# Causal retention followed by sliding-window attention with sinks and RMS norm

A Trainium2 kernel in raw Bass, and a series of changes to it. Each change is traced through the code, then its result is given.

The kernel walks the 2048 tokens in four blocks of 512, and each block runs four retention heads and then a post section with sliding-window attention, gating and a final RMS norm. PE forms products of F32R high and low parts in the eight PSUM banks of `ps`; ACT copies out high parts and runs Exp, Silu and Square; DVE forms low parts, masks and reductions; Pool takes the inverse roots. Large scratch views such as `rot`, `smask`, `qt`, `probs` and `rdiag` share the SBUF buffer `ff`, and high and low parts such as `qhl` and `shl` share `fr`. Every engine runs its own instruction stream, and semaphores order them: `Count` declares how often each one rises per head and per post section, and `Place` turns a count within a section into the value to wait for.

## The inputs

The reference program's inputs, by name, type and shape:

~~~text
x: float32 [1, 2048, 1024]
ret_norm: float32 [1, 1024]
ret_w_in: float32 [1, 1024, 6144]
ret_w_out: float32 [1, 2048, 1024]
kv_norm: float32 [1024]
w_kv: float32 [1024, 256]
swa_norm: float32 [1, 1024]
swa_w_in: float32 [1, 1024, 2048]
swa_sinks: float32 [1, 16]
swa_w_out: float32 [1, 1024, 1024]
final_norm: float32 [1024]
~~~

## The kernel

This version passes the check below. Parts that the changes do not touch are left out, as marked.

~~~python
from contextlib import ExitStack
import numpy as np
import concourse.bass as bass
from concourse import mybir
F32 = mybir.dt.float32
F32R = mybir.dt.float32r
I32 = mybir.dt.int32
ALU = mybir.AluOpType
ACT = mybir.ActivationFunctionType
AX_X = mybir.AxisListType.X
P = 128
SEQ, D = 2048, 1024
BT = 512
BLOCKS = SEQ // BT
TT = BT // P
KT = D // P
HEADS, DK, DV = 4, 256, 512
RC = 256
SH, SKV, SD = 16, 2, 64
CH = 64
NCH = BT // CH
EPS = 1e-6
X_ORDER = (4, 5, 6, 7, 0, 1, 2, 3)
NEG = -1e30
CHUNK = 2048
HEAD_CHUNKS = 8
POST_CHUNKS = 14
KV, Q0, Q1, O0 = 0, 1, 5, 10
GATE_CHUNK = [3, 3, 4, 4, 7, 7, 8, 9]
HALF_CHUNKS = (8, 9)
STEP_CHUNK = {0: 6, 3: 7, 7: 8, 10: 9, 12: 10, 15: 11}
BLOCK_CHUNKS = HEADS * HEAD_CHUNKS + POST_CHUNKS
class Count:
    def __init__(self, sem, head=0, post=0, unit=1, credit=0):
        self.sem, self.head, self.post = sem, head, post
        self.unit, self.credit = unit, credit
        self.total = HEADS * head + post
class Place:
    def __init__(self, section, b=0, h=None):
        self.section, self.b, self.h = section, b, h
    def __call__(self, c, n):
# ... lines 42 to 51 left out
def build(nc, x, x_t, stream, rope_a, rope_b, mask, ident, ret_cols, gains, sinks, fnorm, out):
    with ExitStack() as ctx:
        def sb(name, shape, dt=F32):
            return ctx.enter_context(nc.sbuf_tensor(name, shape, dt))
        def count(name, **kw):
            return Count(ctx.enter_context(nc.semaphore(name)), **kw)
        ps = ctx.enter_context(nc.psum_tensor("ps", [P, 8, 512], F32))
# ... lines 59 to 62 left out
        split_w = nc.dram_tensor("split_w", [BLOCK_CHUNKS * P, 2, CHUNK], F32, kind="Internal").ap()
# ... lines 64 to 97 left out
        sd = sb("sd", [P, 2, 4])
        esum = sb("esum", [P, 2, 4])
        esk = sb("esk", [P, 2, 4])
        den = sb("den", [P, 4])
        rinv = sb("rinv", [P, 4])
        junk = sb("junk", [P, 16])
        fr = sb("fr", [P, 12288], F32R)
        qhl = [fr[:, i * 1024:(i + 1) * 1024].rearrange("p (d t) -> p d t", d=2) for i in range(2)]
        khl = [fr[:, 2048 + i * 1024:2048 + (i + 1) * 1024].rearrange("p (d t) -> p d t", d=2) for i in range(2)]
        shl = [fr[:, 2048 + i * 1024:2048 + (i + 1) * 1024].rearrange("p (c k q) -> p c k q", c=2, k=2) for i in range(2)]
        kthl = [fr[:, 4096 + i * 1024:4096 + (i + 1) * 1024].rearrange("p (t d) -> p t d", t=TT) for i in range(2)]
        vhl = [fr[:, 6144 + i * 2048:6144 + (i + 1) * 2048].rearrange("p (t e) -> p t e", t=TT) for i in range(2)]
        ythl = [fr[:, 6144 + i * 2048:6144 + (i + 1) * 2048].rearrange("p (e t) -> p e t", e=4) for i in range(2)]
        rhl = [fr[:, 10240 + i * 1024:10240 + (i + 1) * 1024].rearrange("p (d e) -> p d e", d=2) for i in range(2)]
        y2hl = [fr[:, i * 4096:(i + 1) * 4096].rearrange("p (k t) -> p k t", k=KT) for i in range(2)]
        pthl = [fr[:, 8192 + i * 1024:8192 + (i + 1) * 1024].rearrange("p (a c) -> p a c", a=2) for i in range(2)]
        ff = sb("ff", [P, 10240])
        rot = ff[:, 0:1024].rearrange("p (d t) -> p d t", d=2)
        sinp = ff[:, 1024:2048].rearrange("p (d t) -> p d t", d=2)
        on = ff[:, 0:2048].rearrange("p (t e) -> p t e", t=TT)
        sg = ff[:, 2048:4096].rearrange("p (t e) -> p t e", t=TT)
        krot = ff[:, 4096:5120].rearrange("p (d t) -> p d t", d=2)
        smask = ff[:, 5120:6144].rearrange("p (c k) -> p c k", c=2)
        qt = ff[:, 0:4096].rearrange("p (i n f c) -> p i n f c", i=2, n=NCH, f=4)
        sgt = ff[:, 4096:8192].rearrange("p (f t) -> p f t", f=KT)
        probs = ff[:, 8192:9216].rearrange("p (a j k) -> p a j k", a=2, j=4)
        rrow = cosa[:, 0, :]
        rdiag = ff[:, 8704:9216].rearrange("p (t k) -> p t k", t=TT)
        qrot = ff[:, 9216:9728]
        qsin = ff[:, 9728:10240]
        fn = ff[:, 9216:10240]
        xt = ff[:, 0:4096].rearrange("p (k t) -> p k t", k=KT)
# ... lines 130 to 169 left out
        k_hi = count("k_hi", head=1)
        k_lo = count("k_lo", head=1)
        v_mm = count("v_tile", head=3)
        v_hi = count("v_hi", head=4)
        v_lo = count("v_lo", head=4)
        kt_mm = count("k_transposed", head=1)
        kt_hi = count("kt_hi", head=1)
        kt_lo = count("kt_lo", head=1)
        s_mm = count("scores", head=2)
        s_masked = count("scores_masked", head=2)
        s_hi = count("s_hi", head=2)
        s_lo = count("s_lo", head=2)
        u_mm = count("state_update", head=2)
        a_new = count("state_new", head=2, credit=1)
        r_hi = count("r_hi", head=2)
        r_lo = count("r_lo", head=2)
        o_cross = count("o_cross_terms", head=1)
        o_mm = count("o_tile", head=4, credit=1)
        o_stat = count("o_stats", head=4)
# ... lines 189 to 244 left out
        INITS, CONSTS = 6, 4
        passed = ctx.enter_context(nc.semaphore("waits_passed"))
        block = ctx.enter_context(nc.Block())
        def chunk_view(c, kt):
            return [w[c % 2].rearrange("p (k n) -> p k n", k=kt) for w in (whi, wlo)]
# ... lines 250 to 261 left out
            def width(n):
                return CHUNK // 2 if n - HEADS * HEAD_CHUNKS in HALF_CHUNKS else CHUNK
            def raw_source(n):
                post = n - HEADS * HEAD_CHUNKS
                row = n - (post > HALF_CHUNKS[0])
                first = CHUNK // 2 if post == HALF_CHUNKS[1] else 0
                return stream[row * P:(row + 1) * P, first:first + width(n)]
            def store_chunk(n):
                sp.wait_ge(w_ready[n % 2].sem, 16 * (n // 2 + 1))
                sp.dma_start(split_w[n * P:(n + 1) * P, :, 0:width(n)],
                             whl[n % 2][:, :, 0:width(n)].bitcast(F32)).then_inc(w_stored[n % 2].sem, 16)
# ... lines 273 to 284 left out
            def load_split(at, c, src, width):
                sp.wait_ge(w_used.sem, at(w_used, c - 1))
                sp.dma_start(whl[c % 2][:, :, 0:width].bitcast(F32), src).then_inc(w_ready[c % 2].sem, 16)
# ... lines 288 to 306 left out
            def x_root(n):
                cols = slice(4, 16) if n else slice(0, 4)
                pool.wait_ge(xms_done.sem, n + 1)
                pool.tensor_tensor(xall[:, cols], xms[:, cols], mhalf[:, cols], ALU.pow).then_inc(xrstd_done.sem, 1)
            def h_root(at, n):
                pool.wait_ge(ms_done.sem, at(ms_done, n))
                pool.tensor_tensor(rstd[:, :], ms[:, :], mhalf[:, 0:4], ALU.pow).then_inc(rstd_done.sem, 1)
# ... lines 314 to 328 left out
            def o_root(at):
                pool.wait_ge(o_var.sem, at(o_var, 1))
                pool.tensor_tensor(ors[:, :], ov2[:, :], mhalf[:, 0:4], ALU.pow).then_inc(o_rstd.sem, 1)
# ... lines 332 to 359 left out
        def _(pe):
            def three(dst, lhs, rhs, start, stop):
                pe.matmul(dst, lhs[0], rhs[0], start=start, stop=False)
                pe.matmul(dst, lhs[0], rhs[1], start=False, stop=False)
                return pe.matmul(dst, lhs[1], rhs[0], start=False, stop=stop)
# ... lines 365 to 372 left out
            def w_wait(at, c):
                pe.wait_ge(w_ready[c % 2].sem, at(w_ready[c % 2], c // 2 + 1))
            def next_rms_row(at, bank):
                pe.wait_ge(xdiag_done.sem, at(xdiag_done, 1))
                for t in range(TT):
                    mm = pe.matmul(ps[:, bank, t * P:(t + 1) * P], rdiag[:, t, :], idt[:, :], start=True, stop=True)
                mm.then_inc(xrow_mm.sem, 1)
            def one_block(b, first, last):
                def one_head(h, begin=False):
# ... lines 382 to 411 left out
                            n = 2 * t + d
                            tr = pe.transpose(ps[:, 6 + n // 4, (n % 4) * P:(n % 4 + 1) * P],
                                              krot[:, d, t * P:(t + 1) * P], idt[:, :])
                    tr.then_inc(kt_mm.sem, 1)
                    pe.wait_ge(q_lo.sem, at(q_lo, 1))
                    pe.wait_ge(k_lo.sem, at(k_lo, 1))
                    for c in range(2):
                        for k in range(2):
                            for d in range(2):
                                key, qry = slice((2 * c + k) * P, (2 * c + k + 1) * P), slice(c * RC, (c + 1) * RC)
                                mm = three(ps[:, 4 + c, k * RC:(k + 1) * RC], [v[:, d, key] for v in khl],
                                           [v[:, d, qry] for v in qhl], d == 0, d == 1)
                        mm.then_inc(s_mm.sem, 1)
                    w_wait(at, 4 - 1)
                    for t in range(TT):
                        mm = over_tokens(t, t, 3, DV, xs, 4, 4, False, True)
                        mm.then_inc(v_mm.sem if t < 3 else w_used.sem, 1)
                    def update(c, times=1):
                        for d in range(2):
                            for k in range(2):
# ... lines 432 to 436 left out
                        mm.then_inc(u_mm.sem, times)
                    def cross(t):
                        for d in range(2):
                            mm = three(ps[:, 4 + t, :], [v[:, d, t * P:(t + 1) * P] for v in qhl],
                                       [v[:, d, :] for v in rhl], d == 0, False)
                        return mm
                    def inner(t, alone=False):
                        c = t // 2
                        for k in range(t % 2 + 1):
                            mm = three(ps[:, 4 + t, :], [v[:, c, k, (t % 2) * P:(t % 2 + 1) * P] for v in shl],
                                       [v[:, 2 * c + k, :] for v in vhl], alone and k == 0, k == t % 2)
                        mm.then_inc(o_mm.sem, 1)
                    pe.wait_ge(kt_lo.sem, at(kt_lo, 1))
                    pe.wait_ge(v_lo.sem, at(v_lo, 2))
                    update(0, 2 if last else 1)
                    pe.wait_ge(r_lo.sem, at(r_lo, 1))
                    pe.wait_ge(s_lo.sem, at(s_lo, 2))
                    if not first:
                        cross(0)
# ... lines 456 to 465 left out
                    def transpose_y(t):
                        pe.wait_ge(y_done.sem, at(y_done, t + 1))
                        for e in range(4):
                            tr = pe.transpose(ps[:, 4 + t, e * P:(e + 1) * P], on[:, t, e * P:(e + 1) * P], idt[:, :])
                        tr.then_inc(yt_mm.sem, 1)
# ... lines 471 to 521 left out
                def transpose_q(i, t):
                    pe.wait_ge(q2_rot.sem, at(q2_rot, 2 * (4 * i + t + 1)))
                    for f in range(4):
                        tr = pe.transpose(ps[:, (4 if i == 0 else 0) + t, f * P:(f + 1) * P],
                                          qrot[:, f * P:(f + 1) * P], idt[:, :])
                    tr.then_inc(q2_tr.sem, 1)
# ... lines 528 to 563 left out
                        pe.wait_ge(rrow_done.sem, at(rrow_done, 1))
                    gate_half(f, 0)
                    gate_half(f, 1)
                    if f == 0:
                        transpose_q(0, 3)
                def scores(s):
                    i, n = divmod(s, NCH)
                    if n == 0:
                        pe.wait_ge(q2_out.sem, at(q2_out, 4 * (i + 1)))
                    if s >= 2:
                        pe.wait_ge(e_done.sem, at(e_done, s - 1))
                    step = 6 if n % 2 else 5
                    for r in range(2):
                        mm = pe.matmul(ps[:, 4 + s % 2, r * 256:(r + 1) * 256],
                                       qt[:, i, n, 2 * r:2 * r + 2, :].rearrange("p f c -> p (f c)"),
                                       kwin[:, :, n // 2:n // 2 + step + 1:step, :], start=True, stop=True)
                    mm.then_inc(qk.sem, 1)
                def transpose_p(s):
                    pe.wait_ge(p_done.sem, at(p_done, s + 1))
                    if s >= 1:
                        pe.wait_ge(pt_lo.sem, at(pt_lo, s))
                    for j in range(4):
                        tr = pe.transpose(ps[:, 6, j * P:(j + 1) * P], probs[:, s % 2, j, :], idt[:, :])
                    tr.then_inc(p_tr.sem, 1)
                def values(s):
                    n = s % NCH
                    pe.wait_ge(pt_lo.sem, at(pt_lo, s + 1))
                    if s >= 1:
                        pe.wait_ge(y2.sem, at(y2, 2 * s))
                    if s == 0:
                        pe.wait_ge(v_win.sem, at(v_win, 2))
                    three(ps[:, 7, :], [vwin[:, w, n % 2, n // 2, :] for w in range(2)],
                          [v[:, s % 2, :] for v in pthl], True, True).then_inc(pv.sem, 1)
                def window_out(n, half, t):
                    w = chunk_view(2 * half + n, 4)
                    for k in range(4):
                        mm = three(ps[:, 4 * n + t, :], [v[:, 4 * half + k, t * P:(t + 1) * P] for v in y2hl],
                                   [v[:, k, :] for v in w], half == 0 and k == 0, half == 1 and k == 3)
                    if t == 3:
                        mm.then_inc(w_used.sem, 1)
                    elif half == 1:
                        mm.then_inc(o2_mm.sem, 1)
                def filler(s):
                    if s == 0:
                        w_wait(at, Q1)
                    if s < 2:
                        pe.wait_ge(g2_scaled.sem, at(g2_scaled, 2 * s + 2))
                        query_tile(1, 0, 2 * s)
                        query_tile(1, 0, 2 * s + 1)
                    elif s < 6:
                        if s == 2:
                            w_wait(at, Q1 + 2 - 1)
                        query_tile(1, 1, s - 2)
                    elif s < 14:
                        f, half = divmod(s - 6 + 8, 2)
                        if half == 0:
                            pe.wait_ge(q2_out.sem, at(q2_out, f + 1))
                        gate_half(f, half)
                    else:
                        if s == 14:
                            w_wait(at, O0)
                            pe.wait_ge(y2_lo.sem, at(y2_lo, 4))
                        pe.wait_ge(g2_scaled.sem, at(g2_scaled, s - 14 + 5))
                        window_out(0, 0, s - 14)
                for s in range(16 + 2):
                    if s < 16:
                        scores(s)
                    if 4 <= s < 8:
                        transpose_q(1, s - 4)
                    if s >= 16:
                        filler(s)
                    if s >= 2:
                        values(s - 2)
                    if 1 <= s < 17:
                        transpose_p(s - 1)
                    if s < 16:
                        filler(s)
                w_wait(at, O0 + 2 - 1)
                pe.wait_ge(e_done.sem, at(e_done, 16))
                for t in range(TT):
                    if t == 2:
                        pe.wait_ge(pt_lo.sem, at(pt_lo, 16))
                    if t == 3:
                        pe.wait_ge(y2.sem, at(y2, 32))
                    window_out(1, 0, t)
# ... lines 649 to 661 left out
        def _(act):
            def square_sums(at, final):
                for t in range(TT):
                    if final:
                        act.wait_ge(h2_add.sem, at(h2_add, 5 + t))
                    act.activation(squares[:, t, :], hres[:, t, :], ACT.Square, accum_out=ssq[:, t:t + 1]).then_inc(sq_sum.sem, 1)
            def load_xt(i, blk):
                act.dma_start(xt[:, 4 * i:4 * i + 4, :],
                              x_t[bass.ds(blk * P, P), i * 4 * BT:(i + 1) * 4 * BT].rearrange("p (k t) -> p k t", k=4)
                              ).then_inc(xt_loaded[i].sem, 16)
            def load_ropes(blk):
                act.dma_start(cosa[:, :, :], rope_a[bass.ds(blk * P, P), :].rearrange("p (a t) -> p a t", a=2)).then_inc(ropes_loaded.sem, 16)
                act.dma_start(cosb[:, :, :], rope_b[bass.ds(blk * P, P), :].rearrange("p (a t) -> p a t", a=2)).then_inc(ropes_loaded.sem, 16)
            def load_x(blk):
                act.dma_start(hres[:, :, :], x[bass.ds(blk * BT, BT), :].rearrange("(t p) d -> p t d", p=P)).then_inc(x_loaded.sem, 16)
            def next_hi(at, half):
                act.wait_ge(xt_loaded[half].sem, at(xt_loaded[half], 1))
                for k in range(4 * half, 4 * half + 4):
                    act.activation(xhi[:, k, :], xt[:, k, :], ACT.Copy, scale=gain[:, 0, k:k + 1]).then_inc(x_hi.sem, 1)
            def load_rows(blk):
                act.dma_start(xtok, x[blk * BT:(blk + 1) * BT, :].rearrange("(t p) d -> p t d", p=P)).then_inc(xtok_loaded.sem, 16)
            def row_squares(blk):
                act.wait_ge(xtok_loaded.sem, 16 * blk)
                for t in range(TT):
                    ins = act.activation(xtok[:, t, :], xtok[:, t, :], ACT.Square, accum_out=xssq[:, 4 * blk + t:4 * blk + t + 1])
                ins.then_inc(xsq_sum.sem, 1)
            load_xt(1, 0)
            load_xt(0, 0)
            load_x(0)
            load_ropes(0)
            act.wait_ge(gain_loaded.sem, 16)
            next_hi(Place("start"), 1)
            next_hi(Place("start"), 0)
            act.wait_ge(x_loaded.sem, 16)
            for t in range(TT):
                ins = act.activation(squares[:, t, :], hres[:, t, :], ACT.Square, accum_out=xssq[:, t:t + 1])
            ins.then_inc(xsq_sum.sem, 1)
            act.wait_ge(consts.sem, 16 * CONSTS)
            act.wait_ge(inits.sem, INITS)
            def store_out(blk):
                for t in range(TT):
                    act.wait_ge(fin.sem, Place("post", blk)(fin, t + 1))
                    act.dma_start(out[bass.ds(blk * BT + t * P, P), :], hres[:, t, :]).then_inc(out_stored.sem, 16)
            def one_block(b, first, last):
                def one_head(h, seam=False):
                    at = Place("head", b, h)
                    col = lambda n: rcol[:, bass.ds(h * 16 + n, 1)]
                    st = state[:, bass.ds(h * (2 * DV), 2 * DV)]
                    act.wait_ge(o_mm.sem, at(o_mm, 0))
                    act.wait_ge(rope_rot.sem, at(rope_rot, 2))
                    act.activation(qhl[0], rot, ACT.Copy).then_inc(q_hi.sem, 1)
                    act.wait_ge(rope_rot.sem, at(rope_rot, 4))
                    act.activation(khl[0], krot, ACT.Copy).then_inc(k_hi.sem, 1)
                    if first and h == 0:
                        act.wait_ge(xrow_mm.sem, 1)
                        load_rows(1)
                    act.wait_ge(a_new.sem, at(a_new, 0))
                    act.sem_inc(passed, 1)
                    act.activation(rhl[0].rearrange("p d e -> p (d e)"), st, ACT.Copy, scale=col(12)).then_inc(r_hi.sem, 1)
                    act.wait_ge(kt_mm.sem, at(kt_mm, 1))
                    act.activation(kthl[0].rearrange("p t d -> p (t d)"), ps[:, 6:8, :].rearrange("p a c -> p (a c)"),
                                   ACT.Copy).then_inc(kt_hi.sem, 1)
                    act.wait_ge(s_mm.sem, at(s_mm, 2))
                    for c in range(2):
                        act.wait_ge(s_masked.sem, at(s_masked, c + 1))
                        act.activation(shl[0][:, c].rearrange("p k q -> p (k q)"), smask[:, c, :], ACT.Copy).then_inc(s_hi.sem, 1)
                    if seam:
                        store_out(b - 1)
                    act.wait_ge(vcol_done.sem, at(vcol_done, 0))
                    for t in range(TT):
                        if t < 3:
                            act.wait_ge(v_mm.sem, at(v_mm, t + 1))
                        else:
                            act.wait_ge(w_used.sem, at(w_used, 4))
                        act.sem_inc(passed, 1)
                        act.activation(vhl[0][:, t, :], ps[:, t, :], ACT.Copy, scale=vcol[:, h, t:t + 1]).then_inc(v_hi.sem, 1)
                    act.wait_ge(a_new.sem, at(a_new, 1))
                    act.wait_ge(o_cross.sem, at(o_cross, 1))
                    act.sem_inc(passed, 1)
                    act.activation(rhl[0].rearrange("p d e -> p (d e)"), st, ACT.Copy, scale=col(12)).then_inc(r_hi.sem, 1)
                    if seam:
                        act.wait_ge(out_stored.sem, Place("post", b - 1)(out_stored, 4))
                        load_x(b)
                    if first and h < BLOCKS - 1:
                        row_squares(h + 1)
                        if h + 2 < BLOCKS:
                            act.wait_ge(xsq_sum.sem, h + 2)
                            load_rows(h + 2)
                    def yt_to_hi(t):
                        act.wait_ge(yt_mm.sem, at(yt_mm, t + 1))
                        act.activation(ythl[0][:, :, t * P:(t + 1) * P], ps[:, 4 + t, :].rearrange("p (e c) -> p e c", e=4),
                                       ACT.Copy).then_inc(yt_hi.sem, 1)
                    act.wait_ge(o_bias.sem, at(o_bias, 1))
                    for t in range(TT):
                        act.activation(on[:, t, :], ps[:, 4 + t, :], ACT.Identity, scale=oscale[:, t:t + 1],
                                       bias=obias[:, t:t + 1]).then_inc(o_norm.sem, 1)
                    for t in range(TT):
                        if t < 3:
# ... lines 760 to 774 left out
                for k in range(KT):
                    act.wait_ge(ht_done.sem, at(ht_done, k + 1))
                    act.activation(xhi[:, k, :], ps[:, k, :], ACT.Copy).then_inc(x_hi.sem, 1)
                square_sums(at, False)
                act.activation(kwin[:, :, 5, :], kwin[:, :, 9, :], ACT.Copy).then_inc(k_carry.sem, 1)
                act.wait_ge(k_parts.sem, at(k_parts, 2))
                act.wait_ge(v_carry.sem, at(v_carry, 1))
                for t in range(TT):
                    act.activation(vwin[:, 0, 1, t, :], ps[:, t, P:2 * P], ACT.Copy, scale=rstd[:, t:t + 1]).then_inc(v2_hi.sem, 1)
                act.wait_ge(k_tr.sem, at(k_tr, 1))
                act.wait_ge(k_carry.sem, at(k_carry, 1))
                for g in range(SKV):
                    rows = slice(g * SD, (g + 1) * SD)
                    for odd in range(2):
                        act.activation(kwin[rows, g, 6 * odd:6 * odd + 4, :],
                                       ps[rows, 0, :].rearrange("p (t o c) -> p t o c", t=TT, o=2)[:, :, odd, :],
                                       ACT.Copy).then_inc(k_win.sem, 1)
                act.wait_ge(rrow_mm.sem, at(rrow_mm, 1))
                act.activation(rrow, ps[:, 1, :], ACT.Copy).then_inc(rrow_done.sem, 1)
                def store_q(i, t):
                    act.wait_ge(q2_tr.sem, at(q2_tr, 4 * i + t + 1))
                    act.activation(qt[:, i, 2 * t:2 * t + 2, :, :],
                                   ps[:, (4 if i == 0 else 0) + t, :].rearrange("p (f n c) -> p n f c", f=4, n=2),
                                   ACT.Copy, scale=SD ** -0.5).then_inc(q2_out.sem, 1)
                def gate_silu(f):
                    act.wait_ge(g2_scaled.sem, at(g2_scaled, f + 1))
                    act.activation(sgt[:, f, :], sgt[:, f, :], ACT.Silu).then_inc(g2_silu.sem, 1)
# ... lines 802 to 804 left out
                    gate_silu(f)
                def split_y(f):
                    act.activation(y2hl[0][:, f, :], sgt[:, f, :], ACT.Copy).then_inc(y2_hi.sem, 1)
                for s in range(18):
                    if s < 16:
                        act.wait_ge(nm_done.sem, at(nm_done, s + 1))
                        if s >= 2:
                            act.wait_ge(p_tr.sem, at(p_tr, s - 1))
                        for j in range(4):
                            act.activation(probs[:, s % 2, j, :], ps[:, 4 + s % 2, j * P:(j + 1) * P], ACT.Exp, bias=nm[:, s % 2, j:j + 1],
                                           accum_out=esum[:, s % 2, j:j + 1])
                        act.wait_ge(sd_done.sem, at(sd_done, s + 1))
                        act.activation(esk[:, s % 2, :], sd[:, s % 2, :], ACT.Exp).then_inc(e_done.sem, 1)
                    if 4 <= s < 8:
                        store_q(1, s - 4)
                    if s >= 1 and s < 17:
                        act.wait_ge(p_tr.sem, at(p_tr, s))
                        if s >= 3:
                            act.wait_ge(pv.sem, at(pv, s - 2))
                        act.activation(pthl[0][:, (s - 1) % 2, :], ps[:, 6, :], ACT.Copy).then_inc(pt_hi.sem, 1)
                    if s == 16:
                        for f in range(4, 8):
# ... lines 827 to 856 left out
        def _(dve):
            def less_hi(dst, src, hi, c):
                return dve.tensor_tensor(dst, src, hi.bitcast(F32), ALU.subtract).then_inc(c.sem, 1)
            def scaled_less_hi(dst, src, scale, hi, c):
                return dve.scalar_tensor_tensor(dst, src, scale, hi.bitcast(F32), ALU.mult, ALU.subtract).then_inc(c.sem, 1)
            def mean_square(at, n, squares):
                dve.wait_ge(sq_sum.sem, at(sq_sum, squares))
                dve.tensor_scalar(ms[:, :], ssq[:, :], 1.0 / D, EPS, ALU.mult, ALU.add).then_inc(ms_done.sem, 1)
            def spread(root, c):
                dve.tensor_tensor(rdiag, ones[:, :].unsqueeze(1).broadcast_to([P, TT, P]),
                                  root[:, :].unsqueeze(2).broadcast_to([P, TT, P]), ALU.mult).then_inc(c.sem, 1)
            def next_root(at, blk):
                dve.tensor_copy(xrstd[:, :], xall[:, bass.ds(blk * 4, 4)]).then_inc(vcol_step.sem, 1)
                dve.wait_ge(vcol_step.sem, at(vcol_step, 1))
                dve.tensor_tensor(vcol[:, :, :], rcol[:, :].rearrange("p (h c) -> p h c", h=HEADS)[:, :, 0:4],
                                  xrstd[:, :].unsqueeze(1).broadcast_to([P, HEADS, 4]), ALU.mult).then_inc(vcol_done.sem, 1)
                spread(xrstd, xdiag_done)
            def scale_ropes(at, bank):
                dve.wait_ge(ropes_loaded.sem, at(ropes_loaded, 2))
                dve.wait_ge(xrow_mm.sem, at(xrow_mm, 1))
                dve.tensor_tensor(cosa[:, :, :], cosa[:, :, :], ps[:, bank:bank + 1, :].broadcast_to([P, 2, BT]),
                                  ALU.mult).then_inc(ropes_scaled.sem, 1)
            def next_lo(at, first, n):
                k = X_ORDER[n]
                dve.wait_ge(x_hi.sem, at(x_hi, first + n + 1))
                scaled_less_hi(xlo[:, k, :], xt[:, k, :], gain[:, 0, k:k + 1], xhi[:, k, :], x_lo)
            def split_chunk(n):
                dve.wait_ge(w_hi.sem, n + 1)
                if chunk_gain(n) is None:
                    ins = dve.tensor_tensor(wlo[n % 2], raw[n % 2][:, :], whi[n % 2].bitcast(F32), ALU.subtract)
                else:
                    norm, first_kt, kts, width = chunk_gain(n)
                    lo, hi, src = [v[:, 0:width].rearrange("p (k n) -> p k n", k=kts) for v in (wlo[n % 2], whi[n % 2], raw[n % 2])]
                    for k in range(kts):
                        ins = dve.scalar_tensor_tensor(lo[:, k, :], src[:, k, :], gain[:, norm, first_kt + k:first_kt + k + 1],
                                                       hi[:, k, :].bitcast(F32), ALU.mult, ALU.subtract)
                ins.then_inc(w_ready[n % 2].sem, 16)
# ... lines 894 to 907 left out
            def norm_tile(blk, t, roots):
                dve.wait_ge(rstd_done.sem, Place("post", blk)(rstd_done, roots))
                dve.scalar_tensor_tensor(hres[:, t, :], hres[:, t, :], rstd[:, t:t + 1], fn[:, :],
                                         ALU.mult, ALU.mult).then_inc(fin.sem, 1)
            def final_norm(blk):
                dve.wait_ge(fn_loaded.sem, Place("post", blk)(fn_loaded, 1))
                for t in range(TT):
                    norm_tile(blk, t, 2)
            def one_block(b, first, last):
                def one_head(h, seam=False):
# ... lines 918 to 924 left out
                    def rope(n, dst):
                        both = [P, 2, BT]
                        dve.tensor_tensor(rot, ps[:, 2 * n:2 * n + 2, :], cosa[:, 0:1, :].broadcast_to(both), ALU.mult).then_inc(rope_mul.sem, 1)
                        dve.tensor_tensor(sinp, ps[:, 2 * n:2 * n + 2, :], cosa[:, 1:2, :].broadcast_to(both), ALU.mult).then_inc(rope_mul.sem, 1)
                        dve.wait_ge(rope_mul.sem, at(rope_mul, 2 * n + 2))
                        dve.tensor_tensor(dst[:, 0, :], rot[:, 0, :], sinp[:, 1, :], ALU.subtract).then_inc(rope_rot.sem, 1)
                        dve.tensor_tensor(dst[:, 1, :], rot[:, 1, :], sinp[:, 0, :], ALU.add).then_inc(rope_rot.sem, 1)
                    dve.wait_ge(ropes_scaled.sem, at(ropes_scaled, 0))
                    dve.wait_ge(w_used.sem, at(w_used, 1))
# ... lines 934 to 947 left out
                    if first:
                        split_chunk(n0 + 3)
                    if seam:
                        final_norm(b - 1)
                    dve.wait_ge(kt_hi.sem, at(kt_hi, 1))
                    less_hi(kthl[1].rearrange("p t d -> p (t d)"), ps[:, 6:8, :].rearrange("p a c -> p (a c)"),
                            kthl[0].rearrange("p t d -> p (t d)"), kt_lo)
                    for c in range(2):
                        dve.wait_ge(s_mm.sem, at(s_mm, c + 1))
                        dve.tensor_tensor(smask[:, c, :], ps[:, 4 + c, :], tri[:, :], ALU.mult).then_inc(s_masked.sem, 1)
                    for c in range(2):
                        dve.wait_ge(s_masked.sem, at(s_masked, c + 1))
                        dve.wait_ge(s_hi.sem, at(s_hi, c + 1))
                        less_hi(shl[1][:, c].rearrange("p k q -> p (k q)"), smask[:, c, :],
                                shl[0][:, c].rearrange("p k q -> p (k q)"), s_lo)
                    if first:
                        split_chunk(n0 + 4)
                    for t in range(TT):
                        dve.wait_ge(v_hi.sem, at(v_hi, t + 1))
                        scaled_less_hi(vhl[1][:, t, :], ps[:, t, :], vcol[:, h, t:t + 1], vhl[0][:, t, :], v_lo)
                    def state_update(c, times=1):
                        dve.wait_ge(u_mm.sem, at(u_mm, c + 1))
                        dve.wait_ge(r_lo.sem, at(r_lo, c + 1))
                        dve.scalar_tensor_tensor(st, st, col(12), ps[:, 2 * c:2 * c + 2, :].rearrange("p d e -> p (d e)"),
                                                 ALU.mult, ALU.add).then_inc(a_new.sem, times)
                    def statistics(t):
                        dve.wait_ge(o_mm.sem, at(o_mm, t + 1))
# ... lines 975 to 990 left out
                    dve.wait_ge(o_mv.sem, at(o_mv, 4))
                    dve.tensor_tensor(ov[:, :], mv[:, :, 1], col(4, 4), ALU.mult).then_inc(o_var1.sem, 1)
                    dve.wait_ge(o_var1.sem, at(o_var1, 1))
                    dve.tensor_scalar(ov2[:, :], ov[:, :], EPS, None, ALU.add).then_inc(o_var.sem, 1)
                    dve.wait_ge(o_rstd.sem, at(o_rstd, 1))
                    dve.tensor_tensor(oscale[:, :], ors[:, :], col(8, 4), ALU.mult).then_inc(o_scale.sem, 1)
                    dve.wait_ge(o_scale.sem, at(o_scale, 1))
                    dve.scalar_tensor_tensor(obias[:, :], mv[:, :, 0], -1.0, oscale[:, :], ALU.mult, ALU.mult).then_inc(o_bias.sem, 1)
                    def gate_y(t):
                        dve.wait_ge(o_norm.sem, at(o_norm, t + 1))
                        dve.wait_ge(g_silu.sem, at(g_silu, t + 1))
                        dve.tensor_tensor(on[:, t, :], on[:, t, :], sg[:, t, :], ALU.mult).then_inc(y_done.sem, 1)
                    def split_yt(t):
                        dve.wait_ge(yt_hi.sem, at(yt_hi, t + 1))
                        less_hi(ythl[1][:, :, t * P:(t + 1) * P], ps[:, 4 + t, :].rearrange("p (e c) -> p e c", e=4),
                                ythl[0][:, :, t * P:(t + 1) * P], yt_lo)
# ... lines 1007 to 1076 left out
                dve.tensor_copy(vwin[0:SD, :, 0], vwin[0:SD, :, 1].bitcast(F32)).then_inc(v_win.sem, 1)
                dve.tensor_copy(vwin[SD:P, :, 0, 1:4, :], vwin[SD:P, :, 1, 0:3, :].bitcast(F32)).then_inc(v_win.sem, 1)
                def rope_q(i, t):
                    m = 4 * i + t
# ... lines 1081 to 1094 left out
                    for dst, a in ((r, 0), (q, 1)):
                        dve.tensor_tensor(dst.rearrange("p (g c) -> p g c", c=32), src,
                                          cosb[:, a, t * 32:(t + 1) * 32].unsqueeze(1).broadcast_to([P, 16, 32]),
                                          ALU.mult).then_inc(q2_parts.sem, 1)
                    dve.wait_ge(q2_parts.sem, at(q2_parts, 2 * m + 2))
                    r, q = halves(r, 8), halves(q, 8)
                    dve.tensor_tensor(r[:, :, 0, :], r[:, :, 0, :], q[:, :, 1, :], ALU.subtract).then_inc(q2_rot.sem, 1)
                    dve.tensor_tensor(r[:, :, 1, :], r[:, :, 1, :], q[:, :, 0, :], ALU.add).then_inc(q2_rot.sem, 1)
                def scale_gate(f):
                    if f in (0, 2, 4):
                        dve.wait_ge(g2_mm.sem, at(g2_mm, f // 2 + 1))
                    else:
                        dve.wait_ge(w_used.sem, at(w_used, GATE_CHUNK[f] + 1))
                    dve.tensor_tensor(sgt[:, f, :], ps[:, f % 4, :], rrow, ALU.mult).then_inc(g2_scaled.sem, 1)
                for t in range(TT):
                    if first and t == 1:
                        split_chunk(n0 + 3)
                    rope_q(0, t)
                dve.wait_ge(rrow_done.sem, at(rrow_done, 1))
                if first:
                    split_chunk(n0 + 4)
                for f in range(4):
                    if first and f == 2:
                        split_chunk(n0 + Q1)
                    scale_gate(f)
                def row_max(s):
                    i, n = divmod(s, NCH)
                    src = ps[:, 4 + s % 2, :].rearrange("p (j k) -> p j k", j=4)
                    dve.wait_ge(qk.sem, at(qk, s + 1))
                    if n == 0:
                        dve.wait_ge(nprev_set.sem, at(nprev_set, 0))
                        dve.tensor_scalar(src[:, :, CH:2 * CH], src[:, :, CH:2 * CH], nprev[:, 0:1], None, ALU.add).then_inc(qk_masked.sem, 1)
                        dve.wait_ge(qk_masked.sem, at(qk_masked, i + 1))
                    if s >= 1:
                        dve.wait_ge(mxs_done.sem, at(mxs_done, s))
                        dve.wait_ge(sd_done.sem, at(sd_done, s))
                    dve.tensor_reduce(mx[:, :], src, AX_X, ALU.max).then_inc(mx_done.sem, 1)
                    dve.wait_ge(mx_done.sem, at(mx_done, s + 1))
                    dve.tensor_tensor(mxs[:, :], mx[:, :], sink[:, i, :], ALU.max).then_inc(mxs_done.sem, 1)
                    dve.wait_ge(mxs_done.sem, at(mxs_done, s + 1))
                    dve.tensor_scalar(nm[:, s % 2, :], mxs[:, :], -1.0, None, ALU.mult).then_inc(nm_done.sem, 1)
                    dve.tensor_tensor(sd[:, s % 2, :], sink[:, i, :], mxs[:, :], ALU.subtract).then_inc(sd_done.sem, 1)
                def probabilities(s):
                    dve.wait_ge(e_done.sem, at(e_done, s + 1))
                    if s >= 1:
                        dve.wait_ge(p_done.sem, at(p_done, s))
                    dve.tensor_tensor(den[:, :], esum[:, s % 2, :], esk[:, s % 2, :], ALU.add).then_inc(den_done.sem, 1)
                    dve.wait_ge(den_done.sem, at(den_done, s + 1))
                    dve.reciprocal(rinv[:, :], den[:, :]).then_inc(rinv_done.sem, 1)
                    dve.wait_ge(rinv_done.sem, at(rinv_done, s + 1))
                    dve.tensor_tensor(probs[:, s % 2], probs[:, s % 2], rinv[:, :].unsqueeze(2).broadcast_to([P, 4, P]), ALU.mult).then_inc(p_done.sem, 1)
                def split_pt(s):
                    dve.wait_ge(pt_hi.sem, at(pt_hi, s + 1))
                    less_hi(pthl[1][:, s % 2, :], ps[:, 6, :], pthl[0][:, s % 2, :], pt_lo)
                def gate(s):
                    i, n = divmod(s, NCH)
                    dve.wait_ge(pv.sem, at(pv, s + 1))
                    for g in range(SKV):
# ... lines 1153 to 1155 left out
                        if i == 0:
                            dve.tensor_tensor(to, o, to, ALU.mult).then_inc(y2.sem, 1)
                        else:
                            dve.tensor_copy(to, o).then_inc(y2.sem, 1)
                def split_y(f):
                    dve.wait_ge(y2_hi.sem, at(y2_hi, f + 1))
                    less_hi(y2hl[1][:, f, :], sgt[:, f, :], y2hl[0][:, f, :], y2_lo)
# ... lines 1163 to 1217 left out
                    def mean_square_of(t):
                        dve.wait_ge(sq_sum.sem, at(sq_sum, 5 + t))
                        dve.tensor_scalar(ms[:, t:t + 1], ssq[:, t:t + 1], 1.0 / D, EPS, ALU.mult, ALU.add).then_inc(ms_done.sem, 1)
# ... lines 1221 to 1238 left out
    def rope(dim):
        inv = (1.0 / (np.float32(10000.0) ** (np.arange(0, dim, 2, dtype=np.float32) / np.float32(dim)))).astype(np.float32)
        ang = (np.arange(SEQ, dtype=np.float32)[:, None] * inv[None, :]).astype(np.float32)
        return np.cos(ang), np.sin(ang)
# ... lines 1243 to 1289 left out
def kernel(**inputs):
# ... lines 1291 to 1296 left out
    aps = {k: nc.dram_tensor(f"in_{k}", list(v.shape), F32, kind="ExternalInput").ap() for k, v in arrays.items()}
    res = nc.dram_tensor("out_0", [SEQ, D], F32, kind="ExternalOutput").ap()
# ... lines 1299 to 1302 left out
~~~

## The check

Each version is built for the chip and then run in the instruction-level simulator with its race detector on. The run must end, and the outputs must be finite and agree with the reference within bounds. A version can fail by a data race (a PSUM bank conflict among them), a semaphore race, a deadlock, NaN or inf, wrong values, a read of memory that it has not written, or a refusal by the build. The simulator fills memory that was never written with NaN and refuses most reads of bytes that still belong to an earlier tile.

## Change 1, to the kernel above

This one passes the check and is taken as given; a later change starts from it.

~~~diff
--- before.py
+++ after.py
@@ -570,13 +570,15 @@
                     i, n = divmod(s, NCH)
                     if n == 0:
                         pe.wait_ge(q2_out.sem, at(q2_out, 4 * (i + 1)))
-                    if s >= 2:
-                        pe.wait_ge(e_done.sem, at(e_done, s - 1))
+                    if s >= 1:
+                        pe.wait_ge(e_done.sem, at(e_done, s))
                     step = 6 if n % 2 else 5
                     for r in range(2):
-                        mm = pe.matmul(ps[:, 4 + s % 2, r * 256:(r + 1) * 256],
-                                       qt[:, i, n, 2 * r:2 * r + 2, :].rearrange("p f c -> p (f c)"),
-                                       kwin[:, :, n // 2:n // 2 + step + 1:step, :], start=True, stop=True)
+                        for g in range(SKV):
+                            rows, at_r = slice(g * SD, (g + 1) * SD), (s % 2) * 256 + r * P
+                            mm = pe.matmul(ps[:, 4 + g, at_r:at_r + P],
+                                           qt[rows, i, n, 2 * r:2 * r + 2, :].rearrange("p f c -> p (f c)"),
+                                           kwin[rows, g, n // 2:n // 2 + step + 1:step, :], start=True, stop=True)
                     mm.then_inc(qk.sem, 1)
                 def transpose_p(s):
                     pe.wait_ge(p_done.sem, at(p_done, s + 1))
@@ -626,16 +628,16 @@
                         pe.wait_ge(g2_scaled.sem, at(g2_scaled, s - 14 + 5))
                         window_out(0, 0, s - 14)
                 for s in range(16 + 2):
-                    if s < 16:
-                        scores(s)
-                    if 4 <= s < 8:
-                        transpose_q(1, s - 4)
                     if s >= 16:
                         filler(s)
                     if s >= 2:
                         values(s - 2)
                     if 1 <= s < 17:
                         transpose_p(s - 1)
+                    if s < 16:
+                        scores(s)
+                    if 4 <= s < 8:
+                        transpose_q(1, s - 4)
                     if s < 16:
                         filler(s)
                 w_wait(at, O0 + 2 - 1)
@@ -811,7 +813,7 @@
                         if s >= 2:
                             act.wait_ge(p_tr.sem, at(p_tr, s - 1))
                         for j in range(4):
-                            act.activation(probs[:, s % 2, j, :], ps[:, 4 + s % 2, j * P:(j + 1) * P], ACT.Exp, bias=nm[:, s % 2, j:j + 1],
+                            act.activation(probs[:, s % 2, j, :], ps[:, 4 + j % 2, (s % 2) * 256 + (j // 2) * P:(s % 2) * 256 + (j // 2 + 1) * P], ACT.Exp, bias=nm[:, s % 2, j:j + 1],
                                            accum_out=esum[:, s % 2, j:j + 1])
                         act.wait_ge(sd_done.sem, at(sd_done, s + 1))
                         act.activation(esk[:, s % 2, :], sd[:, s % 2, :], ACT.Exp).then_inc(e_done.sem, 1)
@@ -1119,11 +1121,12 @@
                     scale_gate(f)
                 def row_max(s):
                     i, n = divmod(s, NCH)
-                    src = ps[:, 4 + s % 2, :].rearrange("p (j k) -> p j k", j=4)
+                    src = ps[:, 4:6, (s % 2) * 256:(s % 2 + 1) * 256].rearrange("p g (r k) -> p r g k", r=2)
+                    pairs = lambda v: v.rearrange("p (r g) -> p r g", r=2)
                     dve.wait_ge(qk.sem, at(qk, s + 1))
                     if n == 0:
                         dve.wait_ge(nprev_set.sem, at(nprev_set, 0))
-                        dve.tensor_scalar(src[:, :, CH:2 * CH], src[:, :, CH:2 * CH], nprev[:, 0:1], None, ALU.add).then_inc(qk_masked.sem, 1)
+                        dve.tensor_scalar(src[:, :, :, CH:2 * CH], src[:, :, :, CH:2 * CH], nprev[:, 0:1], None, ALU.add).then_inc(qk_masked.sem, 1)
                         dve.wait_ge(qk_masked.sem, at(qk_masked, i + 1))
                     if s >= 1:
                         dve.wait_ge(mxs_done.sem, at(mxs_done, s))
~~~

## Change 2, to the kernel above

~~~diff
--- before.py
+++ after.py
@@ -418,8 +418,8 @@
                     for c in range(2):
                         for k in range(2):
                             for d in range(2):
-                                key, qry = slice((2 * c + k) * P, (2 * c + k + 1) * P), slice(c * RC, (c + 1) * RC)
-                                mm = three(ps[:, 4 + c, k * RC:(k + 1) * RC], [v[:, d, key] for v in khl],
+                                key, qry = slice((2 * c + k) * P, (2 * c + k + 1) * P), slice(c * RC + k * P, (c + 1) * RC)
+                                mm = three(ps[:, 4 + c, k * (RC + P):(k + 1) * RC], [v[:, d, key] for v in khl],
                                            [v[:, d, qry] for v in qhl], d == 0, d == 1)
                         mm.then_inc(s_mm.sem, 1)
                     w_wait(at, 4 - 1)
~~~

For the second key tile of each chunk, the retention score matmuls now cover only the second query tile and write only columns 384 to 511 of the bank. Two things are to be checked: whether columns 256 to 383 of banks 4 and 5 hold written, finite values whenever the `smask` multiply reads the whole bank, and whether `inner` takes from `shl` only blocks that the matmuls computed.

For k == 0 the matmuls write columns 0 to 255 of bank 4 + c. For k == 1, `k * (RC + P)` is 384, so they write 384 to 511. `s_mm` rises after both, and DVE then multiplies `ps[:, 4 + c, :]`, all 512 columns, by `tri[:, :]`. In head 0 of the first block the full-width output tiles `ps[:, 4 + t, :]` of `inner` are still to come: their matmuls read `shl`, which is filled from `smask`, the product of this very multiply. No printed call writes columns 256 to 383 of bank 5 earlier, so for c == 1 they are read before a value stands in them. The mask does not help, since the operand is fetched whatever it is multiplied by.

`inner` takes k == 0 with query block 0 for even t, and k == 0 and k == 1 with query block 1 for odd t. Those are columns 0 to 127, 128 to 255 and 384 to 511, all computed. The block of second keys and first queries goes unused, so on a chip its leftover content would not reach the output; the check still refuses the read.

Verdict: it reads memory that it has not written, or goes out of bounds.

Result: the version read memory that it had not written, or went out of bounds.

~~~text
RuntimeError: Attempt to read data for psum tensor ps (id: 1) accessed memory that's partially uninitialized
~~~

## Change 3, to the kernel above

~~~diff
--- before.py
+++ after.py
@@ -16,6 +16,7 @@
 KT = D // P
 HEADS, DK, DV = 4, 256, 512
 RC = 256
+SEEN = RC + P
 SH, SKV, SD = 16, 2, 64
 CH = 64
 NCH = BT // CH
@@ -104,7 +105,7 @@
         fr = sb("fr", [P, 12288], F32R)
         qhl = [fr[:, i * 1024:(i + 1) * 1024].rearrange("p (d t) -> p d t", d=2) for i in range(2)]
         khl = [fr[:, 2048 + i * 1024:2048 + (i + 1) * 1024].rearrange("p (d t) -> p d t", d=2) for i in range(2)]
-        shl = [fr[:, 2048 + i * 1024:2048 + (i + 1) * 1024].rearrange("p (c k q) -> p c k q", c=2, k=2) for i in range(2)]
+        shl = [fr[:, 2048 + i * 1024:2048 + (i + 1) * 1024].rearrange("p (c m) -> p c m", c=2)[:, :, 0:SEEN] for i in range(2)]
         kthl = [fr[:, 4096 + i * 1024:4096 + (i + 1) * 1024].rearrange("p (t d) -> p t d", t=TT) for i in range(2)]
         vhl = [fr[:, 6144 + i * 2048:6144 + (i + 1) * 2048].rearrange("p (t e) -> p t e", t=TT) for i in range(2)]
         ythl = [fr[:, 6144 + i * 2048:6144 + (i + 1) * 2048].rearrange("p (e t) -> p e t", e=4) for i in range(2)]
@@ -117,7 +118,7 @@
         on = ff[:, 0:2048].rearrange("p (t e) -> p t e", t=TT)
         sg = ff[:, 2048:4096].rearrange("p (t e) -> p t e", t=TT)
         krot = ff[:, 4096:5120].rearrange("p (d t) -> p d t", d=2)
-        smask = ff[:, 5120:6144].rearrange("p (c k) -> p c k", c=2)
+        smask = ff[:, 5120:6144].rearrange("p (c m) -> p c m", c=2)[:, :, 0:SEEN]
         qt = ff[:, 0:4096].rearrange("p (i n f c) -> p i n f c", i=2, n=NCH, f=4)
         sgt = ff[:, 4096:8192].rearrange("p (f t) -> p f t", f=KT)
         probs = ff[:, 8192:9216].rearrange("p (a j k) -> p a j k", a=2, j=4)
@@ -176,7 +177,7 @@
         kt_hi = count("kt_hi", head=1)
         kt_lo = count("kt_lo", head=1)
         s_mm = count("scores", head=2)
-        s_masked = count("scores_masked", head=2)
+        s_masked = count("scores_masked", head=4)
         s_hi = count("s_hi", head=2)
         s_lo = count("s_lo", head=2)
         u_mm = count("state_update", head=2)
@@ -418,8 +419,8 @@
                     for c in range(2):
                         for k in range(2):
                             for d in range(2):
-                                key, qry = slice((2 * c + k) * P, (2 * c + k + 1) * P), slice(c * RC, (c + 1) * RC)
-                                mm = three(ps[:, 4 + c, k * RC:(k + 1) * RC], [v[:, d, key] for v in khl],
+                                key, qry = slice((2 * c + k) * P, (2 * c + k + 1) * P), slice(c * RC + k * P, (c + 1) * RC)
+                                mm = three(ps[:, 4 + c, k * RC:RC + k * P], [v[:, d, key] for v in khl],
                                            [v[:, d, qry] for v in qhl], d == 0, d == 1)
                         mm.then_inc(s_mm.sem, 1)
                     w_wait(at, 4 - 1)
@@ -443,7 +444,7 @@
                     def inner(t, alone=False):
                         c = t // 2
                         for k in range(t % 2 + 1):
-                            mm = three(ps[:, 4 + t, :], [v[:, c, k, (t % 2) * P:(t % 2 + 1) * P] for v in shl],
+                            mm = three(ps[:, 4 + t, :], [v[:, c, (t % 2 + k) * P:(t % 2 + k + 1) * P] for v in shl],
                                        [v[:, 2 * c + k, :] for v in vhl], alone and k == 0, k == t % 2)
                         mm.then_inc(o_mm.sem, 1)
                     pe.wait_ge(kt_lo.sem, at(kt_lo, 1))
@@ -723,8 +724,8 @@
                                    ACT.Copy).then_inc(kt_hi.sem, 1)
                     act.wait_ge(s_mm.sem, at(s_mm, 2))
                     for c in range(2):
-                        act.wait_ge(s_masked.sem, at(s_masked, c + 1))
-                        act.activation(shl[0][:, c].rearrange("p k q -> p (k q)"), smask[:, c, :], ACT.Copy).then_inc(s_hi.sem, 1)
+                        act.wait_ge(s_masked.sem, at(s_masked, 2 * c + 2))
+                        act.activation(shl[0][:, c, :], smask[:, c, :], ACT.Copy).then_inc(s_hi.sem, 1)
                     if seam:
                         store_out(b - 1)
                     act.wait_ge(vcol_done.sem, at(vcol_done, 0))
@@ -954,12 +955,12 @@
                             kthl[0].rearrange("p t d -> p (t d)"), kt_lo)
                     for c in range(2):
                         dve.wait_ge(s_mm.sem, at(s_mm, c + 1))
-                        dve.tensor_tensor(smask[:, c, :], ps[:, 4 + c, :], tri[:, :], ALU.mult).then_inc(s_masked.sem, 1)
+                        dve.tensor_tensor(smask[:, c, 0:RC], ps[:, 4 + c, 0:RC], tri[:, 0:RC], ALU.mult).then_inc(s_masked.sem, 1)
+                        dve.tensor_tensor(smask[:, c, RC:SEEN], ps[:, 4 + c, RC:SEEN], tri[:, 0:P], ALU.mult).then_inc(s_masked.sem, 1)
                     for c in range(2):
-                        dve.wait_ge(s_masked.sem, at(s_masked, c + 1))
+                        dve.wait_ge(s_masked.sem, at(s_masked, 2 * c + 2))
                         dve.wait_ge(s_hi.sem, at(s_hi, c + 1))
-                        less_hi(shl[1][:, c].rearrange("p k q -> p (k q)"), smask[:, c, :],
-                                shl[0][:, c].rearrange("p k q -> p (k q)"), s_lo)
+                        less_hi(shl[1][:, c, :], smask[:, c, :], shl[0][:, c, :], s_lo)
                     if first:
                         split_chunk(n0 + 4)
                     for t in range(TT):
~~~

The retention scores are packed into `SEEN` columns per chunk by dropping the block of second keys and first queries, and masking becomes two multiplies counted on `s_masked`. Two things are to be checked: whether `tri[:, 0:P]` equals the mask formerly applied to second keys and second queries, and whether block `t % 2 + k` of `shl` holds the scores that `inner` needs for each t and k.

One `tri` serves all heads and both chunks, so it compares positions only: key 128k + p is kept for query q of the chunk where 128k + p <= q. Second keys against second queries formerly met `tri` columns 384 to 511, that is 128 + p <= 128 + q. `tri[:, 0:P]` holds p <= q, the same condition. The k == 1 matmuls take queries from `c * RC + k * P` and write columns 256 to 383, exactly `RC:SEEN`. The multiplies read columns 0 to 255 and 256 to 383, all of them written before `s_mm` rises for that c.

For even t, `inner` takes block 0: first keys, first queries. For odd t, k == 0 takes block 1, first keys and second queries, and k == 1 takes block 2, second keys and second queries. These match `vhl` tile `2 * c + k`.

Each head raises `s_masked` four times, and `head=4` declares it. Both the copy into `shl[0]` and DVE's `less_hi` wait for 2c + 2, which is 2 and 4, so both multiplies of their chunk are covered.

Verdict: it passes the check.

Result: the version passed the check.

## Change 4, on top of change 1

~~~diff
--- before.py
+++ after.py
@@ -570,8 +570,8 @@
                     i, n = divmod(s, NCH)
                     if n == 0:
                         pe.wait_ge(q2_out.sem, at(q2_out, 4 * (i + 1)))
-                    if s >= 1:
-                        pe.wait_ge(e_done.sem, at(e_done, s))
+                    if s >= 2:
+                        pe.wait_ge(e_done.sem, at(e_done, s - 1))
                     step = 6 if n % 2 else 5
                     for r in range(2):
                         for g in range(SKV):
@@ -1131,7 +1131,7 @@
                     if s >= 1:
                         dve.wait_ge(mxs_done.sem, at(mxs_done, s))
                         dve.wait_ge(sd_done.sem, at(sd_done, s))
-                    dve.tensor_reduce(mx[:, :], src, AX_X, ALU.max).then_inc(mx_done.sem, 1)
+                    dve.tensor_reduce(pairs(mx[:, :]), src, AX_X, ALU.max).then_inc(mx_done.sem, 1)
                     dve.wait_ge(mx_done.sem, at(mx_done, s + 1))
                     dve.tensor_tensor(mxs[:, :], mx[:, :], sink[:, i, :], ALU.max).then_inc(mxs_done.sem, 1)
                     dve.wait_ge(mxs_done.sem, at(mxs_done, s + 1))
~~~

The wait on `e_done` in `scores(s)` is lowered by one step, and the row maximum is written through the `pairs` view of `mx`. Two things are to be checked: whether every read of banks 4 and 5 for step s - 1 is ordered before the writes of `scores(s)`, and whether `pairs(mx[:, :])` places each maximum at the j that `sink`, `nm` and the Exp use.

In PE's loop `scores(s)` stands behind `transpose_p(s - 1)`, which waits for `at(p_done, s)`. `probabilities(s - 1)` raises that count after its own wait for `at(e_done, s)`. `e_done` number s comes from ACT behind the four Exp of step s - 1, and ACT is a strict FIFO. Those Exp waited for `nm_done` at s, which `row_max(s - 1)` raises after its mask add, reduction and maximum, each behind a wait for the one before. When PE passes `p_done` at s, all reads of banks 4 and 5 for step s - 1 have thus ended. The lowered wait for `at(e_done, s - 1)` asks for less than PE already knows. For s == 0 the `q2_out` wait for 4 covers the reads in `store_q(0, t)`.

`pairs` splits the four columns of `mx` as r, g, so entry (r, g) is column 2r + g. `src` has the order r, g, k and is reduced over k. `sink[:, i, :]` and `nm` use the four columns flat, and the Exp takes g = `j % 2` and r = `j // 2`. Each maximum lands at its own j.

Verdict: it passes the check.

Result: the version passed the check.

## Change 5, on top of change 3

~~~diff
--- before.py
+++ after.py
@@ -177,7 +177,7 @@
         kt_hi = count("kt_hi", head=1)
         kt_lo = count("kt_lo", head=1)
         s_mm = count("scores", head=2)
-        s_masked = count("scores_masked", head=4)
+        s_masked = count("scores_masked", head=2)
         s_hi = count("s_hi", head=2)
         s_lo = count("s_lo", head=2)
         u_mm = count("state_update", head=2)
~~~

The declared number of `s_masked` increments per head goes from four to two, while the multiplies and the waits stay as they are. Two things are to be checked: whether the declared `head` equals the increments that one head makes on `s_masked`, and whether the copy into `shl[0]` in every head waits for that head's own two multiplies into `smask[:, c, :]`.

One head makes four increments on `s_masked`: for each c, one multiply into `smask[:, c, 0:RC]` and one into `smask[:, c, RC:SEEN]`. The declaration now says `head=2`, and `Count` builds its total from that number, so waits in head h of block 0 start from 2h while the semaphore really stands at 4h.

In head 0 the copies into `shl[0]` wait for 2 and 4, which is right. In head 1 the copy for c == 0 waits for `at(s_masked, 2 * c + 2)`, that is 2 + 2 = 4. Head 0's multiplies alone have brought the semaphore to 4, so this wait passes before head 1 has masked anything. ACT's preceding wait on `s_mm` shows only that PE has finished the scores; DVE's multiply starts from that same semaphore and runs beside ACT. ACT can therefore read `smask[:, 0, :]` while DVE's multiply for head 1 is writing columns 0 to 255 of it, with nothing between the two. DVE's own wait before `less_hi` is lowered in the same way, but `less_hi` also waits for `s_hi`, so the copy on ACT comes first.

Verdict: it fails with a data race.

Result: the version failed with a data race.

~~~text
RaceCondition: Single-core race (core 0)
READ(ff) without proper synchronization with prior op WRITE(ff) which is DVE instruction #93, but this READ is only synchronized with DVE instructions through #89.
Prior Instruction I-8079 : DVE TensorTensor wait:S[scores]>=3 out=[dt.float32@ff_set+5120:[[10240, 128], [1, 256]]] in=[dt.float32@ps_set+2048:[[4096, 128], [1, 256]], dt.float32@tri_set:[[512, 128], [1, 256]]] op=AluOpType.mult  update:S[scores_masked]++1
Current Instruction I-6341 : ACT Activation wait:S[scores_masked]>=4 out=[dt.float32r@fr_set+2048:[[12288, 128], [1, 384]]] in=[dt.float32@ff_set+5120:[[10240, 128], [1, 384]], 0, 1, 0] func=ActivationFunctionType.Copy  update:S[s_hi]++1
~~~

## Change 6, on top of change 3

~~~diff
--- before.py
+++ after.py
@@ -420,7 +420,7 @@
                         for k in range(2):
                             for d in range(2):
                                 key, qry = slice((2 * c + k) * P, (2 * c + k + 1) * P), slice(c * RC + k * P, (c + 1) * RC)
-                                mm = three(ps[:, 4 + c, k * RC:RC + k * P], [v[:, d, key] for v in khl],
+                                mm = three(ps[:, 4 + c, k * (RC + P):(k + 1) * RC], [v[:, d, key] for v in khl],
                                            [v[:, d, qry] for v in qhl], d == 0, d == 1)
                         mm.then_inc(s_mm.sem, 1)
                     w_wait(at, 4 - 1)
~~~

The score matmul for the second key tile now writes columns 384 to 511 of its bank instead of 256 to 383, and nothing else changes. Two things are to be checked: whether the columns `RC:SEEN` that the second `smask` multiply reads are those that this head's matmuls wrote, and whether `inner` with k == 1 finds second keys against second queries in its block of `shl`.

For k == 1, `k * (RC + P)` is 384, so the matmuls write columns 384 to 511 of bank 4 + c; k == 0 writes 0 to 255. `s_mm` rises after both. DVE's second multiply reads `ps[:, 4 + c, RC:SEEN]`, columns 256 to 383, which this head's score matmuls did not touch. In head 0 of the first block the output tiles `ps[:, 4 + t, :]` of `inner` are still to come, since their matmuls read `shl`, which is filled from the product of this multiply. No printed call writes these columns of bank 5 earlier, so for c == 1 the multiply reads 128 columns of bank 5 in which nothing has been written. The first multiply, over columns 0 to 255, is in order.

For odd t and k == 1, `inner` takes block 2 of `shl`, a copy of those same columns after masking. Second keys against second queries lie in columns 384 to 511, beyond `SEEN`, and neither multiply reads them. This second fault would hurt a chip as well, because stale bank content enters the output, but the multiply on DVE comes before any `inner` and is met first.

Verdict: it reads memory that it has not written, or goes out of bounds.

Result: the version read memory that it had not written, or went out of bounds.

~~~text
RuntimeError: Attempt to read data for psum tensor ps (id: 1) accessed memory that's uninitialized
~~~
